# A change to a kernel

A Trainium2 kernel in Tile. Each change is traced through the code before it is run; then its result is given, and at the end why.

## The inputs

From the reference program:

~~~python
D_MODEL = 1024
BATCH = 1
SEQ = 256
DEPTH = 2
MEM_LEN = 256
D_RG = 1024
RG_BLOCKS = 4
RG_BLOCK = D_RG // RG_BLOCKS
RG_C = 8.0
CONV_W = 4
D_ML = 1024
ML_HEADS = 4
ML_HEAD_DIM = D_ML // ML_HEADS
ML_CHUNK = 128
D_XA = 1024
XA_HEADS = 4
XA_HEAD_DIM = D_XA // XA_HEADS
N_BRANCH = 3
N_IN = 2 * D_RG + 2 * D_ML + 2 * ML_HEADS + D_XA + N_BRANCH * D_MODEL
D_FF = 3584
N_EXPERTS = 8
TOP_K = 2
MOE_BLOCK = 128
N_DENSE = (DEPTH + 1) // 2
N_MOE = DEPTH // 2
EPS = 1e-6
DEPTH_2 = 1
GRID_W = 64
DILATED_GROUPS = ((128, 1), (512, 4), (2048, 16))
N_GROUPS_A = len(DILATED_GROUPS)
HEADS_PER_GROUP_A = 8
HEAD_DIM_A = 64
N_HEADS_A = N_GROUPS_A * HEADS_PER_GROUP_A
GROUP_WIDTH_A = HEADS_PER_GROUP_A * HEAD_DIM_A
A_QKV_WIDTH = 3 * N_HEADS_A * HEAD_DIM_A
BAND_BLK = 64
N_HEADS_B = 8
N_KV_B = 2
GQA_GROUP_B = N_HEADS_B // N_KV_B
HEAD_DIM_B = 128
B_Q_WIDTH = N_HEADS_B * HEAD_DIM_B
B_KV_WIDTH = N_KV_B * HEAD_DIM_B
ROPE_THETA = 10000.0
Q_BLOCK = 128
N_BRANCHES = 2
def setup_inputs(seed=0):
    out = dict(first_inputs(seed))
    for name, value in second_inputs(seed + 1).items():
        if name != "x":
            out[name + "_2"] = value
    return out
def setup_inputs(seed=0):
    import zlib
    import numpy as np
    out = dict(_drawn_inputs(seed))
    spreads = {}
    factors = {'rg_b_a': 8.0,
     'rg_b_x': 4.617,
     'ml_b_i': 64.0,
     'mem_norm_g': 7.066,
     'mix_norm_2': 6.999,
     'b_gate_2': 8.0,
     'q_norm_2': 8.0,
     'k_norm_2': 8.0,
     'ffn2_norm_2': 2.901}
    for name, (base, spread) in spreads.items():
        noise = np.random.default_rng([zlib.crc32(name.encode()), seed]).standard_normal(out[name].shape)
        drawn = base * np.exp(spread * noise) if base else spread * noise
        out[name] = jnp.asarray(drawn.astype(out[name].dtype))
    for name, factor in factors.items():
        out[name] = (out[name] * factor).astype(out[name].dtype)
    return out
~~~

## The kernel

This version passes the check below. Parts that the changes do not touch are left out, as marked.

~~~python
import math
from contextlib import ExitStack
import numpy as np
import concourse.bass as bass
import concourse.tile as tile
from concourse import mybir
F32 = mybir.dt.float32
F32R = mybir.dt.float32r
I32 = mybir.dt.int32
U32 = mybir.dt.uint32
AF = mybir.ActivationFunctionType
OP = mybir.AluOpType
AX = mybir.AxisListType
P = 128
T = 256
D = 1024
DK = D // P
# ... lines 18 to 21 left out
D_FF2 = 2816
# ... lines 23 to 28 left out
def _ws(w, cols=256):
# ... lines 30 to 62 left out
    at, n = {}, 0
# ... lines 64 to 68 left out
        at[name] = n
# ... lines 70 to 74 left out
    at, n = {}, 0
    for name, w in CST:
        at[name] = (n, w)
        n += w
    return at, n
def _constants():
    at, n = _cst_index()
# ... lines 82 to 94 left out
    row = (perm // 64).astype(np.float32)
    col = (perm % 64).astype(np.float32)
# ... lines 97 to 101 left out
    sel = np.zeros((4, 4, P), np.float32)
# ... lines 103 to 106 left out
def layout(x):
# ... lines 108 to 114 left out
    at, n = _prm_index()
    prm = np.zeros((P, n), np.float32)
    for name, w in PRM_L:
        for l in range(2):
# ... lines 119 to 123 left out
            prm[:, at[name, l]:at[name, l] + w] = v
    rp = np.concatenate([np.arange(0, P, 2), np.arange(1, P, 2)])
    for name, w in PRM_2:
        v = f[name].reshape(-1)
        if name in ("q_norm_2", "k_norm_2"):
# ... lines 129 to 135 stand in the diff
        w = f["w_in"][l]
        cols = np.concatenate([w[:, 0:4096], w[:, 4104:5128], w[:, 5128:8200]], 1)
        a[f"wz{l}"] = _ws(cols)
        a[f"wif{l}"] = _ws(w[:, 4096:4104], 8)
# ... lines 140 to 162 left out
    qk = pa[:, :2].transpose(0, 3, 2, 1, 4, 5).reshape(D, 3072)
    pv = pa[:, 2].reshape(D, 3, 2, 256).transpose(0, 2, 1, 3).reshape(D, 1536)
    gq = w[:, 4608:5632].reshape(D, 8, P)[:, :, rp].reshape(D, 1024)
    gk = w[:, 5632:5888].reshape(D, 2, P)[:, :, rp].reshape(D, 256)
# ... lines 167 to 173 left out
    bias = np.zeros((8, P, 2, 512), np.float32)
# ... lines 175 to 185 left out
class Step:
    def __init__(self, chunks, fn):
        self.chunks = chunks
        self.fn = fn
class Kernel:
    def __init__(self, tc, A, out, ctx):
        self.tc, self.nc, self.A, self.out = tc, tc.nc, A, out
        self.cst = ctx.enter_context(tc.tile_pool(name="cst", bufs=1))
        self.stream = ctx.enter_context(tc.tile_pool(name="stream", bufs=1))
        self.act = ctx.enter_context(tc.tile_pool(name="act", bufs=1))
        self.ps = ctx.enter_context(tc.tile_pool(name="ps", bufs=1, space=bass.MemoryType.PSUM))
        self.uid = 0
    def name(self, s):
        self.uid += 1
        return f"{s}_{self.uid}"
    def psum(self):
        return self.ps.tile([P, 512], F32, name=self.name("ps"), tag="ps", bufs=8)
# ... lines 203 to 209 stand in the diff
        nc = self.nc
        flat = [c for s in steps for c in s.chunks]
        st = pre or dict(dma=[], split=[], nd=0, ns=0)
        raw, split = st["dma"], st["split"]
# ... lines 214 to 222 left out
            hi = self.stream.tile([P, 2048], F32R, name=self.name("wh"), tag="wh", bufs=SPLIT_BUFS)
# ... lines 224 to 244 left out
    def mm3(self, out, lh, ll, rh, rl, first, last):
        mm = self.nc.tensor.matmul
        mm(out, lh, rh, start=first, stop=False)
        mm(out, lh, rl, start=False, stop=False)
        mm(out, ll, rh, start=False, stop=last)
    def tt(self, out, a, b, op=OP.mult):
        self.nc.vector.tensor_tensor(out=out, in0=a, in1=b, op=op)
    def stt(self, out, a, s, b, op0, op1):
        self.nc.vector.scalar_tensor_tensor(out, a, s, b, op0=op0, op1=op1)
    def ts(self, out, a, s1, s2=None, op0=OP.mult, op1=None):
        if op1 is None:
            self.nc.vector.tensor_scalar(out, a, s1, None, op0=op0)
        else:
            self.nc.vector.tensor_scalar(out, a, s1, s2, op0=op0, op1=op1)
    def actf(self, out, a, f, scale=1.0, bias=0.0, **kw):
        self.nc.scalar.activation(out, a, f, bias=bias, scale=scale, **kw)
    def split(self, src, hi, lo, scale=None):
        if scale is None:
            self.nc.scalar.copy(hi, src)
            self.tt(lo, src, hi.bitcast(F32), OP.subtract)
        else:
            self.actf(hi, src, AF.Identity, scale=scale)
            self.stt(lo, src, scale, hi.bitcast(F32), OP.mult, OP.subtract)
    def split2k(self, src, scale=None):
        hi, lo = self.t2k(F32R), self.t2k(F32R)
        self.split(src, hi, lo, scale)
        return hi, lo
# ... lines 272 to 280 left out
        for _ in range(3):
# ... lines 282 to 286 left out
    def rows(self, col):
        dg = self.t1k()
        for t in range(2):
            self.ts(dg[:, t * P:(t + 1) * P], self.ident, col[:, t:t + 1])
        p = self.psum()
        for t in range(2):
            self.nc.tensor.matmul(p[:, t * P:(t + 1) * P], self.ones, dg[:, t * P:(t + 1) * P],
                                  start=True, stop=True)
        return p[:, :T]
    def sumsq(self, m, src, acc):
        if m == 0:
            self.actf(acc, src, AF.Square)
        else:
            s = self.t1k()
            self.actf(s, src, AF.Square)
            self.tt(acc, acc, s, OP.add)
    def cols(self, acc, p, o=0):
        for t in range(2):
            self.nc.tensor.matmul(p[:, o + t:o + t + 1], acc[:, t * P:(t + 1) * P], self.ones[:, 0:1],
                                  start=True, stop=True)
    def rstd_cols(self, acc):
        p = self.psum()
        self.cols(acc, p)
# ... lines 310 to 316 stand in the diff
        hi, lo = w
        p = p or self.psum()
        for m in range(cols // P):
            for k in range(nk):
                o = k * cols + m * P
# ... lines 322 to 327 left out
    def fx(tiles, k):
        return tiles[k // 2][:, (k % 2) * T:(k % 2 + 1) * T]
    def zmm_tok(self, w, x):
        hi, lo = w
        p = self.psum()
        for t in range(2):
            for k in range(DK):
                xh = self.fx(x[0], k)[:, t * P:(t + 1) * P]
                xl = self.fx(x[1], k)[:, t * P:(t + 1) * P]
# ... lines 337 to 339 left out
    def prm(self, name, l=None, i=0, n=1, half=False):
        at = self.prm_at[name if l is None else (name, l)]
        return (self.prmh_t if half else self.prm_t)[:, at + i:at + i + n]
    def c(self, name):
        o, w = self.cst_at[name]
        return self.cst_t[:, o:o + w]
    def setup(self):
        nc, A = self.nc, self.A
        self.n_act = 37
        self.prm_at, npr = _prm_index()
        self.cst_at, ncs = _cst_index()
        self.X = self.cst.tile([P, DK, T], F32, name="X")
        self.memt = [self.t2k() for _ in range(4)]
        for j in range(4):
            nc.sync.dma_start(self.memt[j].rearrange("p (k t) -> p k t", k=2), A["mem"][:, 2 * j:2 * j + 2, :])
        nc.scalar.dma_start(self.X, A["x"])
        self.prm_t = self.cst.tile([P, npr], F32, name="prm")
# ... lines 357 to 363 stand in the diff
        self.rw = self.cst.tile([P, DK, 8], F32, name="rw")
        nc.gpsimd.dma_start(self.rw, A["rw"])
        self.ident = self.c("ident")
        self.ones = self.cst.tile([P, P], F32, name="ones")
        nc.vector.memset(self.ones, 1.0)
        self.onesr = self.cst.tile([P, P], F32R, name="onesr")
        nc.scalar.copy(self.onesr, self.ones)
        self.ones4 = self.cst.tile([4, T], F32, name="ones4")
# ... lines 372 to 392 left out
    def softplus(self):
# ... lines 394 to 396 left out
        self.actf(e, e, AF.Exp, scale=-1.0)
        self.log1p_exp_neg(e, o, (a, b))
        self.ts(a, lam, -1.0, 0.0, OP.mult, OP.max)
        self.tt(o, o, a, OP.add)
        self.m2sp = self.cst.tile([P, 16], F32, name="m2sp")
# ... lines 402 to 430 stand in the diff
    def mixer(self, l):
        nc, A = self.nc, self.A
        S = {}
        steps = []
        def step(chunks, fn):
# ... lines 436 to 454 stand in the diff
                    self.split(t[:, s], hi[:, s], lo[:, s], g[:, 2 * j + m:2 * j + m + 1])
# ... lines 456 to 471 stand in the diff
                S["mq", c] = self.split2k(self.zmm(w, S["h"]), 1.0 / 16)
            return step([wz(4, c)], fn)
        def gate(b, c):
            def fn(w):
                p = self.zmm(w, S["h"])
                g = self.t2k()
                for m in range(2):
                    s = slice(m * T, (m + 1) * T)
                    self.actf(g[:, s], p[:, s], AF.Tanh, scale=0.5,
                              bias=self.prm("b_merge", l, b * 8 + 2 * c + m, half=True))
                S["g", b, c] = g
            return step([wz(5 + b, c)], fn)
        def ogate(c):
            def fn(w):
                p = self.zmm(w, S["h"])
                S["o", c] = self.t2k()
                self.actf(S["o", c], p, AF.Tanh, scale=0.5)
            return step([wz(3, c)], fn)
        def xs(h):
# ... lines 491 to 508 left out
        def xt(h):
            def fn():
                e, dg = S.pop(("xe", h))
                S["xp", h] = self.split2k(self.transposed(e, dg))
            return step([], fn)
        def xv(h):
# ... lines 515 to 525 left out
        def branch(b, c, key, how):
            def fn(w):
# ... lines 528 to 533 left out
                else:
                    t = self.t2k()
                    self.stt(t, g, 1.0, p, OP.add, OP.mult)
                    self.tt(S["mg", c], S["mg", c], t, OP.add)
                    if how == "last":
# ... lines 539 to 554 stand in the diff
                p = self.zmm(w, S["h"])
                S["u", c] = self.split2k(p)
                y = conv(p, c, "conv_ml_w", "conv_ml_b")
                th = self.t2k()
                self.actf(th, y, AF.Tanh, scale=0.5)
                self.stt(y, th, 1.0, y, OP.add, OP.mult)
                S["c", c] = self.split2k(y)
            return step([wz(2, c)], fn)
        def axchunk(c):
            def fn(w):
                p = self.zmm(w, S["h"])
                y = conv(p, c, "conv_rg_w", "conv_rg_b")
                S["xc", c] = y
                S["xcs", c] = self.split2k(y)
            return step([wz(0, c)], fn)
        def ifgate():
# ... lines 571 to 604 stand in the diff
                ch, cl = S.pop(("c", h))
                uh, ul = S.pop(("u", h))
                for i, key in enumerate(("q", "k")):
                    p = self.psum()
# ... lines 609 to 616 left out
                for t in range(2):
                    for k in range(2):
                        o = (4 + k) * 256
                        s = slice(k * T + t * P, k * T + (t + 1) * P)
                        self.mm3(p[:, t * T:(t + 1) * T], uh[:, s], ul[:, s], hi[:, o:o + 256], lo[:, o:o + 256],
                                 k == 0, k == 1)
                S["v", h] = self.split2k(p)
# ... lines 624 to 633 stand in the diff
                for t in range(2):
                    for d in range(2):
                        o = d * T + t * P
                        s = slice(d * T, (d + 1) * T)
# ... lines 638 to 640 left out
                cm = self.c("cmask")
                for t in range(2):
                    s = slice(t * T, (t + 1) * T)
# ... lines 644 to 650 stand in the diff
            return step([], fn)
        def mn(h):
            def fn():
                wh, wl = S.pop(("w", h))
# ... lines 655 to 665 left out
                em = S.pop(("em", h))
# ... lines 667 to 670 left out
                self.tt(y.rearrange("p (m t) -> p m t", m=2), p.rearrange("p (m t) -> p m t", m=2),
                        den[:, None, :].to_broadcast([P, 2, T]))
                self.stt(y, S.pop(("o", h)), 1.0, y, OP.add, OP.mult)
# ... lines 674 to 689 stand in the diff
                    hi, lo = self.t2k(F32R), self.t2k(F32R)
                    for m in range(2):
                        s = slice(m * T, (m + 1) * T)
                        self.split(y[:, s], hi[:, s], lo[:, s], self.prm("ml_norm_g", l, 2 * h + m, half=True))
                    S["yml", h] = hi, lo
            return step([], fn)
        def rgw(cc):
            def fn(w):
                hi, lo = w
                for bl in range(2):
                    j = 2 * cc + bl
                    xh, xl = S.pop(("xcs", j))
                    th = []
                    for g, bn in enumerate(("rg_b_a", "rg_b_x")):
# ... lines 704 to 711 left out
                        for m in range(2):
                            s = slice(m * T, (m + 1) * T)
                            self.actf(t[:, s], p[:, s], AF.Tanh, scale=0.5,
                                      bias=self.prm(bn, l, 2 * j + m, half=True))
# ... lines 716 to 746 left out
        def aychunk(c):
# ... lines 748 to 758 left out
        def yrg(c):
            def fn():
                y = S.pop(("gel", c))
                self.stt(y, y, 0.5, S.pop(("hrg", c)), OP.mult, OP.mult)
                S["yrg", c] = self.split2k(y)
            return step([], fn)
        def wout(c, post):
            def fn(w):
                x = ([S["mgs", i][0] for i in range(4)], [S["mgs", i][1] for i in range(4)])
                p = self.zmm(w, x)
                self.tt(self.X_pair(c), self.X_pair(c), p.rearrange("p (m t) -> p m t", m=2), OP.add)
                for m in range(2):
                    post(2 * c + m)
# ... lines 772 to 794 stand in the diff
            for t in range(2):
                self.nc.tensor.matmul(p[:, m * T + t * P:m * T + (t + 1) * P], e[:, t * T + m * P:t * T + (m + 1) * P],
                                      dg[:, t * P:(t + 1) * P], start=True, stop=True)
        return p
    def ffn_post(self, g):
        S = {"h": ([], [])}
# ... lines 801 to 809 left out
    def norm_post(self, m):
        if m == 0:
            self.new_acc()
        self.sumsq(m, self.X[:, m, :], self.acc)
    def ffn(self, name, nff, S, alpha, post):
        A = self.A
# ... lines 816 to 828 stand in the diff
            self.tt(v(s), v(p1), rb)
            self.actf(th, s, AF.Tanh, scale=0.5)
            self.tt(v(u), v(p3), rb)
            self.stt(s, th, 1.0, s, OP.add, OP.mult)
# ... lines 833 to 837 left out
        def down(m, h):
            def fn(w):
                if h == 0:
                    S["pd"] = self.psum()
                self.zmm(w, H, nk=nk, cols=P, koff=h * nk, first=h == 0, last=h == 1, p=S["pd"])
                if h == 1:
                    x = self.X[:, m, :]
                    self.stt(x, S.pop("pd")[:, :T], alpha, x, OP.mult, OP.add)
                    post(m)
            return Step([A[name + "w2"][2 * m + h][:, :nk * P]], fn)
# ... lines 848 to 855 stand in the diff
    def moe_post(self):
        S = {"xg": []}
        g = self.prm("norm_ffn_g", 1, 0, 8)
# ... lines 859 to 866 left out
    def moe_route(self, S):
        nc = self.nc
        R = {}
        rs = self.rstd_cols(self.acc)
# ... lines 871 to 880 left out
        mk = self.cst.tile([P, 16], F32, name="mk")
# ... lines 882 to 904 left out
        tri = self.c("tri")
# ... lines 906 to 912 left out
        mc = self.cst.tile([1, 1], F32, name="mc")
# ... lines 914 to 917 left out
        gs = self.cst.tile([P, 2, 16], F32R, name="gs")
# ... lines 919 to 922 left out
        xh = [[self.t2k(F32R) for _ in range(2)] for _ in range(2)]
        xl = [[self.t2k(F32R) for _ in range(2)] for _ in range(2)]
# ... lines 925 to 934 left out
        nc, A = self.nc, self.A
        S = {}
# ... lines 937 to 970 left out
                        nc.tensor.matmul(p[:, T:T + 16], s, R["gs"][:, t, :], start=t == 0, stop=t == 1)
# ... lines 972 to 1003 left out
            def fn():
                h = S.pop(("hm", e, f))
                p = self.psum()
                for k in range(4):
                    nc.tensor.transpose(p[:, k * P:(k + 1) * P], h[:, k * P:(k + 1) * P], self.ident)
                S["ht", e, f] = self.split2k(p, 0.5)
# ... lines 1010 to 1038 left out
        seq = [prep(0)]
# ... lines 1040 to 1056 left out
    def second_start(self):
        g = self.prm("final_norm_g", None, 0, 8)
        rs = self.rstd_rows(self.acc)
        for j in range(4):
            t = self.t2k()
            self.tt(t.rearrange("p (k t) -> p k t", k=2), self.X_pair(j), rs[:, None, :].to_broadcast([P, 2, T]))
            for m in range(2):
                k = 2 * j + m
# ... lines 1065 to 1081 stand in the diff
                    self.split(q, hi[:, :T], lo[:, :T], 0.125)
# ... lines 1083 to 1102 stand in the diff
            def fn():
                b = [self.t2k() for _ in range(2)]
                for t in range(2):
                    nc.gpsimd.dma_start(b[t], A["bias2"][h, :, t * 512:(t + 1) * 512])
# ... lines 1107 to 1110 left out
                for t in range(2):
                    p = self.psum()
                    q = slice(t * P, (t + 1) * P)
                    k = slice(T + t * P, T + (t + 1) * P)
                    self.mm3(p[:, :T], hi[r, q], lo[r, q], hi[r, T:], lo[r, T:], True, True)
# ... lines 1116 to 1122 stand in the diff
                    self.actf(e, e, AF.Exp, bias=mx[:, t:t + 1], accum_out=sm[:, t:t + 1])
                    es.append(e)
                S["e", h] = es, self.softmax_t(None, sm, 2)
            return Step([], fn)
        def dt(h):
            def fn():
                es, dg = S.pop(("e", h))
                p0, p1 = self.psum(), self.psum()
# ... lines 1131 to 1143 left out
        def dv(h):
            hp, off = h // 2, 64 * (h % 2)
            r = slice(off, off + 64)
            def fn():
# ... lines 1148 to 1161 left out
                if h % 4 == 0:
                    S["oa", hp // 2] = self.t2k(F32R), self.t2k(F32R)
                hi, lo = S["oa", hp // 2]
                s = slice((hp % 2) * T, (hp % 2 + 1) * T)
# ... lines 1166 to 1172 stand in the diff
            v = lambda t: t.rearrange("p (m t) -> p m t", m=2)
# ... lines 1174 to 1209 stand in the diff
                qh, ql = S["gq", c]
                kh, kl = S["gk"]
                p = self.psum()
                for t in range(2):
# ... lines 1214 to 1227 left out
        def gt(h):
            def fn():
                e, dg = S.pop(("ge", h))
                S["gp", h] = self.split2k(self.transposed(e, dg))
            return Step([], fn)
        def gpv(h):
            hk = h // 4
            def fn():
# ... lines 1236 to 1243 left out
                    S["ob", h // 2] = self.t2k(F32R), self.t2k(F32R)
                hi, lo = S["ob", h // 2]
                s = slice((h % 2) * T, (h % 2 + 1) * T)
                self.split(p[:, :T], hi[:, s], lo[:, s])
# ... lines 1248 to 1258 stand in the diff
        def branch(b, c):
            def fn(w):
                n = 4 if b == 0 else 8
                key = "oa" if b == 0 else "ob"
# ... lines 1263 to 1273 left out
        def wout(c, post):
            def fn(w):
                x = tuple([S["mgs", i][j] for i in range(4)] for j in range(2))
                p = self.zmm(w, x)
                self.tt(self.X_pair(c), self.X_pair(c), p.rearrange("p (m t) -> p m t", m=2), OP.add)
                for m in range(2):
                    post(2 * c + m)
            return Step([A["wo2"][c]], fn)
        def pipe(s, t, v, heads, fill):
# ... lines 1283 to 1285 left out
            for i in range(n):
# ... lines 1287 to 1289 left out
                out += fill[:k]
                fill = fill[k:]
                if 0 <= i - 1 < len(heads):
                    out.append(t(heads[i - 1]))
# ... lines 1294 to 1305 stand in the diff
    def finish(self):
        nc = self.nc
        rs = self.rstd_rows(self.acc)
        g = self.prm("final_norm_2", None, 0, 8)
# ... lines 1310 to 1313 left out
    def load_mem(self):
        self.memt = [self.t2k() for _ in range(4)]
# ... lines 1316 to 1318 left out
    def build(self, upto=99):
        nc = self.nc
        self.setup()
        st = lambda f: Step([], f)
        def first_norm():
# ... lines 1324 to 1337 stand in the diff
            hold = {}
            def route():
                hold.update(self.moe_route(S))
            steps += [st(route)] + self.moe_pass(hold, 0, None)
# ... lines 1342 to 1347 left out
            steps = []
        if upto > 4:
            def again():
                for m in range(DK):
                    self.norm_post(m)
                self.second_start()
# ... lines 1354 to 1362 stand in the diff
            steps += self.ffn("f2", D_FF2, f2, 0.5, self.norm_post)
        self.run(steps)
        if upto > 7:
# ... lines 1366 to 1368 left out
def hybrid_stack(tc, A, out, upto=99):
    with ExitStack() as ctx:
        Kernel(tc, A, out, ctx).build(upto)
def kernel(**inputs):
# ... lines 1373 to 1378 left out
    A = {k: nc.dram_tensor(f"in_{k}", v.shape, _mybir.dt.from_np(v.dtype), kind="ExternalInput").ap()
# ... lines 1380 to 1389 left out
~~~

## The check

Each version is built for the chip and then run in the instruction-level simulator with its race detector on. The run must end, and the outputs must be finite and agree with the reference within bounds. A version can fail by a data race, a semaphore race, a deadlock, NaN or inf, wrong values, a read of memory that it has not written, or a refusal by the build. The simulator fills memory that was never written with NaN and refuses most reads of bytes that still belong to an earlier tile. Tile gives a tile its slot at its first write; tiles of one tag take their slots in the order in which the code first writes them, while other ready work may be reordered; a deadlock over slots is found when the kernel is built.

## Change 1, to the kernel above

~~~diff
--- before.py
+++ after.py
@@ -129,7 +129,7 @@
             v = v[rp]
         prm[:, at[name]:at[name] + w] = _feat(v)
     a["prm"] = prm
-    a["bif"] = np.stack([f["ml_b_i"][0], f["ml_b_f"][0], f["ml_b_i"][1], f["ml_b_f"][1]], 1).copy()
+    a["bif"] = np.tile(np.concatenate([f["ml_b_i"], f["ml_b_f"]], 1).reshape(1, 16), (P, 1))
     a["rb"] = np.tile(f["router_b"][0][None], (P, 1))
     a["rw"] = np.ascontiguousarray(f["router_w"][0].reshape(DK, P, 8).transpose(1, 0, 2))
     for l in range(2):
@@ -203,7 +203,7 @@
     def t2k(self, dt=F32):
         return self.act.tile([P, 512], dt, name=self.name("a"), tag="a", bufs=self.n_act)
     def t1k(self, dt=F32):
-        return self.act.tile([P, 256], dt, name=self.name("b"), tag="b", bufs=6)
+        return self.act.tile([P, 256], dt, name=self.name("b"), tag="b", bufs=12)
     def small(self, n, dt=F32):
         return self.act.tile([P, n], dt, name=self.name("s"), tag=f"s{n}", bufs=8 if n <= 16 else 3)
     def run(self, steps, keep=0, pre=None):
@@ -310,7 +310,7 @@
         return self.rsqrt(p[:, :2], 2, 1.0 / D)
     def rstd_rows(self, acc):
         p = self.rows(self.rstd_cols(acc))
-        r = self.act.tile([P, T], F32, name=self.name("rs"), tag="rs", bufs=3)
+        r = self.t1k()
         self.nc.scalar.copy(r, p)
         return r
     def zmm(self, w, x, nk=DK, cols=256, koff=0, first=True, last=True, p=None, mo=0):
@@ -357,7 +357,7 @@
         nc.gpsimd.dma_start(self.prm_t, A["prm"])
         self.cst_t = self.cst.tile([P, ncs], F32, name="cstt")
         nc.gpsimd.dma_start(self.cst_t, A["cst"])
-        self.bif = self.cst.tile([4, 4], F32, name="bif")
+        self.bif = self.cst.tile([P, 16], F32, name="bif")
         nc.gpsimd.dma_start(self.bif, A["bif"])
         self.rb = self.cst.tile([P, 8], F32, name="rb")
         nc.gpsimd.dma_start(self.rb, A["rb"])
@@ -402,29 +402,27 @@
         self.m4sp = self.cst.tile([P, 16], F32, name="m4sp")
         self.ts(self.m2sp, o, -2.0)
         self.ts(self.m4sp, o, -4.0)
-    def norm_scaled(self, g, src=None):
-        rs = self.rstd_rows(self.acc)
+    def norm_scaled(self, g, rs):
         hs, ls = [], []
         for j in range(4):
             t = self.t2k()
-            self.tt(t.rearrange("p (k t) -> p k t", k=2), (src or self.X_pair)(j),
-                    rs[:, None, :].to_broadcast([P, 2, T]))
+            self.tt(t.rearrange("p (k t) -> p k t", k=2), self.X_pair(j), rs[:, None, :].to_broadcast([P, 2, T]))
             hi, lo = self.t2k(F32R), self.t2k(F32R)
             for m in range(2):
                 s = slice(m * T, (m + 1) * T)
                 self.split(t[:, s], hi[:, s], lo[:, s], g[:, 2 * j + m:2 * j + m + 1])
             hs.append(hi)
             ls.append(lo)
-        return hs, ls, rs
+        return hs, ls
     def X_pair(self, j):
         return self.X[:, 2 * j:2 * j + 2, :]
     def new_acc(self):
-        self.acc = self.act.tile([P, T], F32, name=self.name("acc"), tag="acc", bufs=2)
+        self.acc = self.t1k()
         return self.acc
     def softmax_t(self, p, sums, n):
         r = self.small(n)
         self.nc.vector.reciprocal(r, sums)
-        dg = self.act.tile([P, n * P], F32, name=self.name("dg"), tag="dg", bufs=2)
+        dg = self.t1k()
         for i in range(n):
             self.ts(dg[:, i * P:(i + 1) * P], self.ident, r[:, i:i + 1])
         return dg
@@ -436,19 +434,10 @@
             return Step(chunks, fn)
         wz = lambda i, c: A[f"wz{l}"][4 * i + c]
         def mem_prep():
-            acc = self.act.tile([P, T], F32, name=self.name("acc"), tag="acc", bufs=2)
-            if l == 0:
-                for m in range(DK):
-                    self.sumsq(m, self.fx(self.memt, m), acc)
-                rs = self.rstd_rows(acc)
-                self.rs_mem = self.cst.tile([P, T], F32, name="rsmem")
-                nc.vector.tensor_copy(self.rs_mem, rs)
             g = self.prm("mem_norm_g", l, 0, 8)
             hs, ls = [], []
             for j in range(4):
                 t = self.memt[j]
-                self.tt(t.rearrange("p (k t) -> p k t", k=2), t.rearrange("p (k t) -> p k t", k=2),
-                        self.rs_mem[:, None, :].to_broadcast([P, 2, T]))
                 hi, lo = self.t2k(F32R), self.t2k(F32R)
                 for m in range(2):
                     s = slice(m * T, (m + 1) * T)
@@ -456,16 +445,42 @@
                 hs.append(hi)
                 ls.append(lo)
             S["mem"] = (hs, ls)
+            if l == 0:
+                self.macc = self.t1k()
+                for m in range(DK):
+                    self.sumsq(m, self.fx(self.memt, m), self.macc)
+        def mem_norm():
+            self.mcol = self.cst.tile([P, 2], F32, name="mcol")
+            self.ts(self.mcol, self.rstd_cols(self.macc), 1.0)
+        def mem_rows():
+            self.mrow = self.cst.tile([P, T], F32, name="mrow")
+            nc.scalar.copy(self.mrow, self.rows(self.mcol))
+        def x_cols():
+            self.xcol = self.rstd_cols(self.acc)
+        def x_rows():
+            self.xrow = self.t1k()
+            nc.scalar.copy(self.xrow, self.rows(self.xcol))
         def x_norm():
-            hs, ls, _ = self.norm_scaled(self.prm("norm_mix_g", l, 0, 8))
-            S["h"] = (hs, ls)
+            S["h"] = self.norm_scaled(self.prm("norm_mix_g", l, 0, 8), self.xrow)
         def kvk(c):
             def fn(w):
-                S["mk", c] = self.split2k(self.zmm(w, S["mem"]))
+                S["mk", c] = self.zmm(w, S["mem"])
             return step([A[f"wkv{l}"][c]], fn)
+        def kvk2(c):
+            def fn():
+                p, t = S["mk", c], self.t2k()
+                self.tt(t.rearrange("p (m t) -> p m t", m=2), p.rearrange("p (m t) -> p m t", m=2),
+                        self.mrow[:, None, :].to_broadcast([P, 2, T]))
+                S["mk", c] = self.split2k(t)
+            return step([], fn)
         def kvv(c):
             def fn(w):
-                S["mv", c] = self.split2k(self.zmm_tok(w, S["mem"]))
+                p = self.zmm_tok(w, S["mem"])
+                hi, lo = self.t2k(F32R), self.t2k(F32R)
+                for t in range(2):
+                    s = slice(t * T, (t + 1) * T)
+                    self.split(p[:, s], hi[:, s], lo[:, s], self.mcol[:, t:t + 1])
+                S["mv", c] = hi, lo
             return step([A[f"wkv{l}"][4 + c]], fn)
         def qxa(c):
             def fn(w):
@@ -539,16 +554,13 @@
                         S["mgs", c] = self.split2k(S["mg", c], 0.5)
             return step([A[f"wbr{l}"][4 * b + c]], fn)
         def conv(p, c, wn, bn):
-            up = self.act.tile([P, 2, T + 3], F32, name=self.name("up"), tag="up", bufs=2)
-            nc.gpsimd.memset(up[:, :, 0:3], 0.0)
-            nc.scalar.copy(up[:, :, 3:], p.rearrange("p (m t) -> p m t", m=2))
             y = self.t2k()
             for m in range(2):
                 f = 2 * c + m
-                o = y[:, m * T:(m + 1) * T]
-                self.actf(o, up[:, m, 0:T], AF.Identity, scale=self.prm(wn, l, 4 * f), bias=self.prm(bn, l, f))
-                for t in range(1, 4):
-                    self.stt(o, up[:, m, t:T + t], self.prm(wn, l, 4 * f + t), o, OP.mult, OP.add)
+                x, o = p[:, m * T:(m + 1) * T], y[:, m * T:(m + 1) * T]
+                self.actf(o, x, AF.Identity, scale=self.prm(wn, l, 4 * f + 3), bias=self.prm(bn, l, f))
+                for d in range(1, 4):
+                    self.stt(o[:, d:], x[:, :T - d], self.prm(wn, l, 4 * f + 3 - d), o[:, d:], OP.mult, OP.add)
             return y
         def uchunk(c):
             def fn(w):
@@ -571,34 +583,56 @@
             def fn(w):
                 hi, lo = w
                 p = self.psum()
-                for g in range(2):
+                for t in range(2):
                     for k in range(DK):
-                        o = k * 8 + g * 4
-                        self.mm3(p[:4, g * T:(g + 1) * T], hi[:, o:o + 4], lo[:, o:o + 4],
-                                 self.fx(S["h"][0], k), self.fx(S["h"][1], k), k == 0, k == DK - 1)
-                r = self.act.tile([4, 8, T], F32, name=self.name("row"), tag="row", bufs=1)
-                ig, fg, e, a, b, lf, R, em = (r[:, i, :] for i in range(8))
-                self.actf(ig, p[:4, :T], AF.Identity, bias=self.bif[:, 2 * l:2 * l + 1])
-                self.actf(fg, p[:4, T:], AF.Identity, bias=self.bif[:, 2 * l + 1:2 * l + 2])
+                        xh = self.fx(S["h"][0], k)[:, t * P:(t + 1) * P]
+                        xl = self.fx(S["h"][1], k)[:, t * P:(t + 1) * P]
+                        self.mm3(p[:, t * 8:t * 8 + 8], xh, xl, hi[:, k * 8:k * 8 + 8], lo[:, k * 8:k * 8 + 8],
+                                 k == 0, k == DK - 1)
+                z = self.small(16)
+                for t in range(2):
+                    self.tt(z[:, t * 8:t * 8 + 8], p[:, t * 8:t * 8 + 8], self.bif[:, l * 8:l * 8 + 8], OP.add)
+                zv = z.rearrange("p (t g) -> p t g", t=2)
+                ig, fg = zv[:, :, 0:4], zv[:, :, 4:8]
+                w = self.small(40)
+                v3 = lambda i: w[:, i * 8:i * 8 + 8].rearrange("p (t g) -> p t g", t=2)
+                e, a, b, lf = (v3(i) for i in range(4))
                 self.actf(e, fg, AF.Abs)
                 self.actf(e, e, AF.Exp, scale=-1.0)
                 self.log1p_exp_neg(e, lf, (a, b))
                 self.stt(lf, fg, 0.0, lf, OP.min, OP.subtract)
-                B = fg
-                nc.vector.tensor_tensor_scan(B, self.ones4, lf, 0.0, op0=OP.mult, op1=OP.add)
-                self.tt(ig, ig, B, OP.subtract)
-                nc.vector.tensor_tensor_scan(R, self.ones4, ig, 0.0, op0=OP.mult, op1=OP.max)
-                self.tt(em, B, R, OP.add)
+                S["ig"], S["lf"] = ig, w[:, 24:32]
+            return step([A[f"wif{l}"][0]], fn)
+        def ifcum():
+            def fn():
+                lf = S["lf"]
+                p = self.psum()
+                tri = self.c("tri")
+                nc.tensor.matmul(p[:, 0:4], tri, lf[:, 0:4], start=True, stop=True)
+                nc.tensor.matmul(p[:, 4:8], self.ones, lf[:, 0:4], start=True, stop=False)
+                nc.tensor.matmul(p[:, 4:8], tri, lf[:, 4:8], start=False, stop=True)
+                B, q = self.small(8), self.small(8)
+                self.tt(B, p[:, :8], lf, OP.add)
+                self.tt(q.rearrange("p (t g) -> p t g", t=2), S.pop("ig"), B.rearrange("p (t g) -> p t g", t=2),
+                        OP.subtract)
+                S["B"], S["ps"] = B, q
+            return step([], fn)
+        def ifrows():
+            def fn():
+                p = self.psum()
+                for i, x in enumerate((S["ps"], S.pop("B"))):
+                    for t in range(2):
+                        o = i * T + t * P
+                        nc.tensor.transpose(p[:4, o:o + P], x[:, t * 4:t * 4 + 4], self.ident)
+                r = self.t2k()
+                R, em = r[:4, :T], r[:4, T:]
+                nc.vector.tensor_tensor_scan(R, self.ones4, p[:4, :T], 0.0, op0=OP.mult, op1=OP.max)
+                self.tt(em, p[:4, T:], R, OP.add)
                 self.actf(em, em, AF.Exp, scale=-1.0)
                 self.ts(em, em, 3e38, None, OP.min)
                 self.ts(R, R, -1.0)
                 S["row"] = r
-                p2 = self.psum()
-                for t in range(2):
-                    nc.tensor.transpose(p2[:, t * 4:t * 4 + 4], ig[:, t * P:(t + 1) * P], self.ident[:4, :4])
-                S["ps"] = self.small(8)
-                nc.vector.tensor_copy(S["ps"], p2[:, :8])
-            return step([A[f"wif{l}"][0]], fn)
+            return step([], fn)
         def mq(h):
             def fn(w):
                 hi, lo = w
@@ -624,10 +658,8 @@
             return step([A[f"wml{l}"][h]], fn)
         def ms(h):
             def fn():
-                p2, p3 = self.psum(), self.psum()
-                for i, (p, r) in enumerate(((p2, 6), (p3, 7))):
-                    nc.tensor.matmul(p[:, :T], self.c("sel")[:4, h * P:(h + 1) * P], S["row"][:, r, :],
-                                     start=True, stop=True)
+                p2 = self.psum()
+                nc.tensor.matmul(p2, self.c("sel")[:4, h * P:(h + 1) * P], S["row"][:4, :], start=True, stop=True)
                 qh, ql = S.pop(("q", h))
                 kh, kl = S.pop(("k", h))
                 p = self.psum()
@@ -644,7 +676,7 @@
                     self.stt(arg[:, s], p2[:, :T], S["ps"][:, t * 4 + h:t * 4 + h + 1], cm[:, s], OP.add, OP.min)
                 self.actf(arg, arg, AF.Exp)
                 em = self.t1k()
-                nc.scalar.copy(em, p3[:, :T])
+                nc.scalar.copy(em, p2[:, T:])
                 self.tt(arg, arg, p)
                 S["w", h] = self.split2k(arg)
                 S["em", h] = em
@@ -674,16 +706,20 @@
                 S["y2", h] = y
                 sq = self.t2k()
                 self.actf(sq, y, AF.Square)
-                self.tt(sq[:, :T], sq[:, :T], sq[:, T:], OP.add)
-                if h == 0:
-                    S["ssml"] = self.psum()
-                self.cols(sq, S["ssml"], 2 * h)
+                S["sq", h] = self.t1k()
+                self.tt(S["sq", h], sq[:, :T], sq[:, T:], OP.add)
             return step([], fn)
-        def mnorm():
-            def fn():
-                r = self.rsqrt(S.pop("ssml")[:, :8], 8, 0.25 / 256)
-                for h in range(4):
-                    pr = self.rows(r[:, 2 * h:2 * h + 2])
+        def mc(h):
+            def fn():
+                p = self.psum()
+                self.cols(S.pop(("sq", h)), p)
+                S["rml", h] = self.small(2)
+                self.ts(S["rml", h], self.rsqrt(p[:, :2], 2, 0.25 / 256), 1.0)
+            return step([], fn)
+        def mnorm(h):
+            def fn():
+                if True:
+                    pr = self.rows(S.pop(("rml", h)))
                     y = S.pop(("y2", h))
                     self.tt(y.rearrange("p (m t) -> p m t", m=2), y.rearrange("p (m t) -> p m t", m=2),
                             pr[:, None, :].to_broadcast([P, 2, T]))
@@ -772,23 +808,29 @@
             return step([A[f"wo{l}"][c]], fn)
         def plain(f):
             return step([], f)
-        seq = [plain(mem_prep), kvk(0), plain(x_norm)]
-        seq += [kvk(c) for c in range(1, 4)] + [kvv(c) for c in range(4)]
         def free_mem():
             S.pop("mem")
-        seq += [plain(free_mem)] + [qxa(c) for c in range(4)]
-        seq += [xs(0), gate(2, 0), xs(1), gate(2, 1), xt(0), xs(2), gate(2, 2), xt(1), xv(0), xs(3), gate(2, 3),
-                xt(2), xv(1), ogate(0), xt(3), xv(2), ogate(1), xv(3), ogate(2), ogate(3)]
-        seq += [ifgate()] + [branch(2, c, "yxa", "first") for c in range(4)]
-        seq += [uchunk(c) for c in range(4)]
-        seq += [mq(0), gate(1, 0), mq(1), ms(0), gate(1, 1), mq(2), ms(1), mn(0), gate(1, 2), mq(3), ms(2), mn(1),
-                gate(1, 3), ms(3), mn(2), axchunk(0), mn(3), axchunk(1), mnorm(), axchunk(2), axchunk(3)]
-        seq += [branch(1, 0, "yml", "mid"), branch(1, 1, "yml", "mid"), rgw(0), branch(1, 2, "yml", "mid"),
-                rgw(1), branch(1, 3, "yml", "mid"), rgscan()]
-        seq += [aychunk(0), yrg(0), aychunk(1), yrg(1), aychunk(2), yrg(2), aychunk(3), yrg(3)]
-        seq += [gate(0, c) for c in range(4)]
-        seq += [branch(0, c, "yrg", "last") for c in range(4)]
-        return seq, wout
+        seq = []
+        if l == 0:
+            seq += [plain(mem_prep), kvk(0), plain(mem_norm), kvk(1), plain(mem_rows), kvk2(0), kvk2(1), plain(x_cols),
+                    kvk(2), kvk2(2), plain(x_rows), kvk(3), kvk2(3), plain(x_norm)]
+        else:
+            seq += [kvk(0), kvk2(0), plain(x_cols), kvk(1), kvk2(1), plain(x_rows), kvk(2), kvk2(2), plain(x_norm),
+                    kvk(3), kvk2(3)]
+        seq += [kvv(c) for c in range(4)] + [plain(free_mem)] + [qxa(c) for c in range(4)]
+        seq += [xs(0), axchunk(0), xs(1), xt(0), axchunk(1), xs(2), xt(1), xv(0), axchunk(2), xs(3), xt(2), xv(1),
+                axchunk(3), xt(3), xv(2), gate(2, 0), xv(3)]
+        seq += [rgw(0), gate(2, 1), rgw(1), branch(2, 0, "yxa", "first"), aychunk(0), branch(2, 1, "yxa", "first"),
+                gate(2, 2), rgscan(), aychunk(1), yrg(0), yrg(1), branch(2, 2, "yxa", "first"), aychunk(2), yrg(2),
+                gate(2, 3), aychunk(3), yrg(3), ifgate(), branch(2, 3, "yxa", "first"), ifcum()]
+        seq += [uchunk(0), ifrows(), ogate(0), gate(0, 0),
+                uchunk(1), mq(0), ogate(1), branch(0, 0, "yrg", "mid"),
+                uchunk(2), mq(1), ms(0), ogate(2), gate(0, 1), branch(0, 1, "yrg", "mid"),
+                uchunk(3), mq(2), ms(1), mn(0), ogate(3), gate(0, 2), mc(0), branch(0, 2, "yrg", "mid"),
+                mq(3), ms(2), mn(1), gate(0, 3), mc(1), mnorm(0), ms(3), mn(2), branch(0, 3, "yrg", "mid"),
+                mc(2), mnorm(1), gate(1, 0), mn(3), gate(1, 1), mnorm(2), mc(3), gate(1, 2), mnorm(3), gate(1, 3)]
+        seq += [branch(1, c, "yml", "last") for c in range(4)]
+        return seq, wout, mem_prep
     def transposed(self, e, dg):
         p = self.psum()
         for m in range(2):
@@ -816,13 +858,17 @@
         H = ([], [])
         n = nff // 256
         seq = []
-        def rs():
-            S["rs"] = self.rstd_rows(self.acc)
+        def cols():
+            S["col"] = self.rstd_cols(self.acc)
+        def rows():
+            S["rs"] = self.t1k()
+            self.nc.scalar.copy(S["rs"], self.rows(S["col"]))
         def up1(w):
             S["p1"] = self.zmm(w, S["h"])
         def up3(w):
-            p3 = self.zmm(w, S["h"])
-            p1 = S.pop("p1")
+            S["p3"] = self.zmm(w, S["h"])
+        def mid():
+            p1, p3 = S.pop("p1"), S.pop("p3")
             v = lambda t: t.rearrange("p (m t) -> p m t", m=2)
             rb = S["rs"][:, None, :].to_broadcast([P, 2, T])
             s, th, u = self.t2k(), self.t2k(), self.t2k()
@@ -848,8 +894,11 @@
         for j in range(n):
             seq.append(Step([A[name + "w1"][j]], up1))
             if j == 0:
-                seq.append(Step([], rs))
+                seq.append(Step([], cols))
             seq.append(Step([A[name + "w3"][j]], up3))
+            if j == 0:
+                seq.append(Step([], rows))
+            seq.append(Step([], mid))
         for m in range(DK):
             seq += [down(m, 0), down(m, 1)]
         return seq
@@ -1065,17 +1114,33 @@
                 self.actf(self.X[:, k, :].rearrange("p (r c a) -> p r c a", r=4, c=4),
                           t[:, m * T:(m + 1) * T].rearrange("p (a c r) -> p r c a", c=4, r=4),
                           AF.Identity, scale=g[:, k:k + 1])
-    def mixer2(self):
+    def mixer2(self, S):
         nc, A = self.nc, self.A
-        S = {}
         win = A["win2"]
-        self.tt_ = None
-        def x_norm():
-            hs, ls, _ = self.norm_scaled(self.prm("mix_norm_2", None, 0, 8))
-            S["h"] = (hs, ls)
+        def x_cols():
+            S["col"] = self.small(2)
+            self.ts(S["col"], self.rstd_cols(self.acc), 1.0)
+        def x_rows():
+            S["rs"] = self.t1k()
+            nc.scalar.copy(S["rs"], self.rows(S["col"]))
+        def scaled(p):
+            t = self.t2k()
+            self.tt(t.rearrange("p (m t) -> p m t", m=2), p.rearrange("p (m t) -> p m t", m=2),
+                    S["rs"][:, None, :].to_broadcast([P, 2, T]))
+            return t
+        def scaled_tok(p, r=True):
+            hi = self.t2k(F32R if r else F32)
+            lo = self.t2k(F32R) if r else None
+            for t in range(2):
+                s = slice(t * T, (t + 1) * T)
+                if r:
+                    self.split(p[:, s], hi[:, s], lo[:, s], S["col"][:, t:t + 1])
+                else:
+                    self.actf(hi[:, s], p[:, s], AF.Identity, scale=S["col"][:, t:t + 1])
+            return (hi, lo) if r else hi
         def qk(hp, g):
             def fn(w):
-                p = self.zmm(w, S["h"])
+                p = scaled(self.zmm(w, S["h"]))
                 q, k = p[:, :T], p[:, T:]
                 if g == 0:
                     hi, lo = self.t2k(F32R), self.t2k(F32R)
@@ -1083,20 +1148,19 @@
                     self.split(k, hi[:, T:], lo[:, T:])
                     S["qk", hp, g] = hi, lo
                 else:
-                    t = self.t2k()
-                    self.actf(t[:, :T], q, AF.Identity, scale=0.125)
-                    nc.scalar.copy(t[:, T:], k)
-                    S["qk", hp, g] = t
+                    self.ts(q, q, 0.125)
+                    S["qk", hp, g] = p
             return Step([win[hp * 3 + g]], fn)
-        def vv(hpp, g):
-            def fn(w):
-                p = self.zmm_tok(w, S["h"])
-                if g == 0:
-                    S["v", hpp, g] = self.split2k(p)
-                else:
-                    S["v", hpp, g] = self.t2k()
-                    nc.scalar.copy(S["v", hpp, g], p)
+        def vv(hpp, g, now=True):
+            def fn(w):
+                S["v", hpp, g] = self.zmm_tok(w, S["h"])
+                if now:
+                    S["v", hpp, g] = scaled_tok(S["v", hpp, g], g == 0)
             return Step([win[12 + hpp * 3 + g]], fn)
+        def vvs(hpp, g):
+            def fn():
+                S["v", hpp, g] = scaled_tok(S["v", hpp, g], g == 0)
+            return Step([], fn)
         def ds(h):
             hp, off = h // 2, 64 * (h % 2)
             r = slice(off, off + 64)
@@ -1116,7 +1180,7 @@
                     for g in (1, 2):
                         x = S["qk", hp, g]
                         nc.tensor.matmul(p[:, T + (g - 1) * P:T + g * P], x[r, q], x[r, k], start=True, stop=True)
-                    e = self.t2k()
+                    e = b[t]
                     nc.vector.tensor_tensor_reduce(out=e, in0=p, in1=b[t], op0=OP.add, op1=OP.max, scale=1.0,
                                                    scalar=-3e38, accum_out=mx[:, t:t + 1])
                     self.ts(mx[:, t:t + 1], mx[:, t:t + 1], -1.0)
@@ -1166,7 +1230,7 @@
                 self.split(p[r, :T], hi[r, s], lo[r, s])
             return Step([], fn)
         def rope(p, g):
-            a, b, c = self.t2k(), self.t2k(), self.t2k()
+            a, b = self.t2k(), self.t2k()
             self.actf(a, p, AF.Identity, scale=g)
             nc.scalar.copy(b[0:64], a[64:128])
             nc.scalar.copy(b[64:128], a[0:64])
@@ -1174,36 +1238,44 @@
             self.tt(v(a), v(a), self.c("cos")[:, None, :].to_broadcast([P, 2, T]))
             self.tt(v(b), v(b), self.c("sin")[:, None, :].to_broadcast([P, 2, T]))
             self.tt(a, a, b, OP.add)
-            self.actf(c, p, AF.Square)
-            return a, c
+            self.actf(p, p, AF.Square)
+            return a, p
         def gk():
             def fn(w):
-                p = self.zmm(w, S["h"])
-                a, sq = rope(p, self.prm("k_norm_2"))
-                pc = self.psum()
+                S["gk"], S["gksq"] = rope(scaled(self.zmm(w, S["h"])), self.prm("k_norm_2"))
+            return Step([win[22]], fn)
+        def gk2():
+            def fn():
+                pc, sq = self.psum(), S.pop("gksq")
                 for j in range(2):
                     self.cols(sq[:, j * T:(j + 1) * T], pc, 2 * j)
-                r = self.rsqrt(pc[:, :4], 4, 1.0 / 128)
+                S["gkc"] = self.rsqrt(pc[:, :4], 4, 1.0 / 128)
+            return Step([], fn)
+        def gk3():
+            def fn():
+                a, r = S["gk"], S.pop("gkc")
                 for j in range(2):
                     s = slice(j * T, (j + 1) * T)
                     self.tt(a[:, s], a[:, s], self.rows(r[:, 2 * j:2 * j + 2]))
                 S["gk"] = self.split2k(a)
-            return Step([win[22]], fn)
+            return Step([], fn)
         def gv():
             def fn(w):
-                S["gv"] = self.split2k(self.zmm_tok(w, S["h"]))
+                S["gv"] = scaled_tok(self.zmm_tok(w, S["h"]))
             return Step([win[23]], fn)
         def gq(c):
             def fn(w):
-                p = self.zmm(w, S["h"])
-                a, sq = rope(p, self.prm("q_norm_2"))
-                pc = self.psum()
+                a, S["gqsq", c] = rope(scaled(self.zmm(w, S["h"])), self.prm("q_norm_2"))
+                S["gq", c] = self.split2k(a)
+            return Step([win[18 + c]], fn)
+        def gq2(c):
+            def fn():
+                pc, sq = self.psum(), S.pop(("gqsq", c))
                 for j in range(2):
                     self.cols(sq[:, j * T:(j + 1) * T], pc, 2 * j)
                 S["gs", c] = self.small(4)
                 self.ts(S["gs", c], self.rsqrt(pc[:, :4], 4, 1.0 / 128), 128.0 ** -0.5)
-                S["gq", c] = self.split2k(a)
-            return Step([win[18 + c]], fn)
+            return Step([], fn)
         def gs(h):
             c, j, hk = h // 2, h % 2, h // 4
             def fn():
@@ -1248,11 +1320,10 @@
             return Step([], fn)
         def gate(b, c):
             def fn(w):
-                p = self.zmm(w, S["h"])
-                g = self.t2k()
+                g = scaled(self.zmm(w, S["h"]))
                 for m in range(2):
                     s = slice(m * T, (m + 1) * T)
-                    self.actf(g[:, s], p[:, s], AF.Tanh, scale=0.5,
+                    self.actf(g[:, s], g[:, s], AF.Tanh, scale=0.5,
                               bias=self.prm("b_gate_2", None, b * 8 + 2 * c + m, half=True))
                 S["g", b, c] = g
             return Step([win[24 + 4 * b + c]], fn)
@@ -1294,12 +1365,15 @@
                 if 0 <= i - 2 < len(heads):
                     out.append(v(heads[i - 2]))
             return out
-        seq = [Step([], x_norm)]
-        seq += [qk(0, g) for g in range(3)] + [qk(1, g) for g in range(3)] + [vv(0, g) for g in range(3)]
-        seq += pipe(ds, dt, dv, range(4), [qk(2, g) for g in range(3)] + [qk(3, g) for g in range(3)]
-                    + [vv(1, g) for g in range(3)])
-        seq += pipe(ds, dt, dv, range(4, 8), [gk(), gv()] + [gq(c) for c in range(4)])
-        seq += pipe(gs, gt, gpv, range(8), [gate(0, c) for c in range(4)] + [branch(0, c) for c in range(4)]
+        seq = [vv(0, 0, False), Step([], x_cols), vv(0, 1, False), Step([], x_rows), vvs(0, 0), vvs(0, 1), vv(0, 2)]
+        seq += [qk(0, g) for g in range(3)]
+        seq += pipe(ds, dt, dv, range(2), [qk(1, g) for g in range(3)])
+        seq += pipe(ds, dt, dv, range(2, 4), [qk(2, g) for g in range(3)])
+        seq += [vv(1, g) for g in range(3)]
+        seq += pipe(ds, dt, dv, range(4, 6), [qk(3, g) for g in range(3)])
+        seq += pipe(ds, dt, dv, range(6, 8), [gk(), gv(), gk2(), gq(0), gk3()])
+        seq += [gq2(0), gq(1), gq2(1), gq(2), gq2(2), gq(3), gq2(3)]
+        seq += pipe(gs, gt, gpv, range(8), [f(0, c) for c in range(4) for f in (gate, branch)]
                     + [gate(1, c) for c in range(4)])
         seq += [branch(1, c) for c in range(4)]
         return seq, wout
@@ -1324,14 +1398,14 @@
             for m in range(DK):
                 self.norm_post(m)
         steps = [st(first_norm)]
-        seq, wout = self.mixer(0)
+        seq, wout, _ = self.mixer(0)
         f0, post0 = self.ffn_post(self.prm("norm_ffn_g", 0, 0, 8))
         steps += seq + [wout(c, post0) for c in range(4)]
         if upto > 1:
             ff = self.ffn("f0", D_FF, f0, 1.0, self.norm_post)
-            steps += ff[:-16] + [st(self.load_mem)] + ff[-16:]
+            seq, wout, prep = self.mixer(1)
+            steps += ff[:-16] + [st(self.load_mem)] + ff[-16:-6] + [st(prep)] + ff[-6:]
         if upto > 2:
-            seq, wout = self.mixer(1)
             S, post = self.moe_post()
             steps += seq + [wout(c, post) for c in range(4)]
         if upto > 3:
@@ -1354,9 +1428,10 @@
                 for m in range(DK):
                     post1(m)
             f1, post1 = self.ffn_post(self.prm("ffn1_norm_2", None, 0, 8))
-            steps += [st(again)] + self.ffn("f1", D_FF2, f1, 0.5, self.norm_post)
+            hm, postm = self.ffn_post(self.prm("mix_norm_2", None, 0, 8))
+            steps += [st(again)] + self.ffn("f1", D_FF2, f1, 0.5, postm)
         if upto > 5:
-            seq, wout = self.mixer2()
+            seq, wout = self.mixer2(hm)
             f2, post2 = self.ffn_post(self.prm("ffn2_norm_2", None, 0, 8))
             steps += seq + [wout(c, post2) for c in range(4)]
         if upto > 6:
~~~

### Trace

1. The hunks, in order.
- `bif` becomes a [128,16] constant, and its tile follows.
- Tag "b" goes from 6 to 12 slots. It takes over `rs`, `acc` and `dg`, whose own tags vanish.
- `norm_scaled` takes `rs`; `mem_prep` no longer normalises; `mcol` and `mrow` are new constants; `kvk2` and `kvv` scale afterwards.
- `conv` drops tag "up" and reads PSUM directly.
- `ifgate` is split into `ifgate`, `ifcum` and `ifrows`. Tag "row" goes, and `r` is now a `t2k` (tag "a").
- `ms` uses one bank for R and em. `mnorm` is per head, with `mc(h)` before it.
- The mixer sequence is reordered; `mem_prep` for layer 1 moves into the ffn.
- ffn is split into `cols`, `rows` and `mid`.
- `mixer2` takes raw h, scales afterwards, and is reordered.
- `build` follows. `self.n_act = 37` does not change.

2. Space. Tag "b" adds 6 × 1 KiB. Removed are `rs` 3 KiB, `acc` 2 KiB, `dg` 2 × 1 KiB (n = 2 at the printed call), `up` about 4 KiB and `row` 8 KiB. The total shrinks.

3. `conv`: is the tap right? Before, tap t read `up[t:T+t]`, that is x[i+t-3] with weight t. Now d = 3-t: `o[:, d:]` gains `x[:, :T-d]` times weight 3-d, and d = 0 uses weight 3. These are equal, with zeros for i < d. One tensor input is in PSUM and the other in SBUF; the Trainium skill's page on PSUM allows VectorE one PSUM tensor input. Legal.

4. Memory normalisation. k is feature-major, so `mrow` scales its columns; v is token-major, so `mcol[:, t]` scales its partitions. `mem_norm` and `mem_rows` precede `kvk2(0)` in layer 0, and both tiles are constants for layer 1. `load_mem` refills `memt` before `prep`. The values agree.

5. `ifcum`: three matmuls share a bank in one quadrant set. `p[:, 0:4]` starts and stops; then `p[:, 4:8]` starts (clearing the bank's bits but not its data) and accumulates with `start=False`. The first group is finished by then, so nothing is lost. If `tri` is strictly triangular, adding `lf` gives the inclusive cumulative sum; its values are not printed.

6. `ms`: `matmul(p2, ..., S["row"][:4, :])` writes 512 fp32 columns, one bank. The two halves are R and em, as `ifrows` writes them. Consistent.

7. Layer-1 `prep` inside the ffn. H holds 14 pairs, 28 "a" slots, and `memt` holds 4: 32. Each j adds 2 and then releases `memt[j]`: 34/33, 35/34, 36/35, 37/36. It fits 37 exactly.

8. The mixer sequence must be counted in tag "a" in the same way. First the rule is calibrated on the old order at `ms(1)`: h 8, mg 4, o 4, u and c of head 3 4, v0 and w0 4, v1 2, q2 k2 v2 6, two gates 2, `arg` 1, w1 2. That is 37. The matmuls of a later step may run before an earlier split gets its slot, because they write only PSUM; this frees q1 and k1. The passing order therefore sits exactly at the limit under this count.

9. New order, after `branch(2, 3)`: h 8 (needed until `gate(1, 3)`), yrg 8 (needed until `branch(0, 3)`), mg 4 = 20. `uchunk(0)` adds 4, `r` 1, `ogate(0)` 1, `gate(0, 0)` 1: 27. `uchunk(1)`: 31. `mq(0)` frees c and u and adds six: 33. `ogate(1)` adds 1 and `branch(0, 0)` consumes its gate: 33.

10. `uchunk(2)`: u 35, y 36, th 37, th released 36, c hi 37, and c lo needs a 38th. Is this already stuck? `mq(1)`'s q, k and v matmuls read c1 and u1 and write three PSUM banks, so they can go ahead and release four tiles. Not stuck here. `v` of `mq(1)` gets room once `ms(0)`'s score matmul releases q0 and k0.

11. `ms(0)`: h 8, yrg 8, mg 4, r 1, o 2, v0 2, q1 k1 v1 6, u2 c2 4, `arg` 1 = 36; w hi 37, w lo needs one more. The run-ahead needs `ogate(2)`, `gate(0,1)`, `branch(0,1)`, `uchunk(3)` and `mq(2)` q and k: six banks of eight, none depending on a blocked tile. c2 is released and work goes on, if the scheduler reaches that far.

12. `ms(1)`, after `uchunk(3)` and `mq(2)`. Take the most favourable case: `ms(1)`'s scores have released q1 and k1, and `mn(0)`'s matmuls have run ahead and released w0 and v0. Live in tag "a": h 8, yrg 8, mg 4, `r` 1 (read until `ms(3)`), o0 o1 o2 3, v1 2, u3 c3 4, q2 k2 v2 6, `arg` 1. The sum is 37. `S["w", h] = self.split2k(arg)` must now first write w1 hi, and no slot is free.

13. What could release one?
- u3 and c3 are read by `mq(3)`, and q2 and k2 by `ms(2)`. Both come after `mc(0), branch(0, 2, "yrg", "mid")`.
- `mc(0)` allocates `p = self.psum()`, first written by `self.cols(S.pop(("sq", h)), p)`. That needs `S["sq", 0]`, made in `mn(0)` from `sq = self.t2k()` and y, both tag "a" and both after w1 in code order.
- Tag "ps" is also first written in code order, so the banks of `branch(0, 2)`, `mq(3)` and `ms(2)` cannot be written before `mc(0)`'s.
- o0 is released by the blocked part of `mn(0)`, v1 by `mn(1)`, which needs w1, and yrg by `branch(0, 3)`, later still. mg, h and `r` are held longer.

The wait closes on itself: w1 waits for a slot, every slot waits for w1 or for steps behind `mc(0)`, and `mc(0)` waits for tiles behind w1. The old order had no such PSUM step between, and neither `r` nor yrg was in tag "a" at that time.

14. Does a left-out line change the count? The lines of `branch` that make mg, and part of `mq`, are not printed. The count takes one tile per mg and a pair each for q and k, the values that gave exactly 37 in step 8.

15. Remaining places. In `mixer2`, `e = b[t]` is elementwise in place, with one PSUM input. `rope` squares `p`, now an SBUF tile from `scaled`, after its last other read. `vv(0, 0, False)` keeps its result in a bank until `vvs`. The q/k scale, the v scale and the gate scale all use S["col"] or S["rs"] after they are written. No value fault is seen.

16. Weighing. The slot cycle in the mixer does not depend on timing: even with every favourable release, w1 needs two slots beyond 37. It would be met at the build, before any value is computed. The residue of doubt lies in unprinted lines that hold or release "a" tiles. The forecast is a deadlock over the slots of tag "a".

Verdict before the run: it deadlocks (chance of passing: 27 in 100).

### Result

The version deadlocked.

~~~text
DeadlockException: Deadlock detected!
Tile a_446_3462 (needed by I-3464, InstTensorCopy from kernel.py::263) is waiting for a slot of tag 'a' of pool 'act' (bufs=37); all of that tag's slots are held by a_256_1862, a_267_1982, a_279_2122, a_280_2123, a_281_2127, a_282_2128, a_287_2186, a_294_2252, a_295_2253, a_307_2378, a_308_2379, a_319_2519, a_334_2609, a_339_2670, a_371_2917, a_397_3105, a_398_3106, a_409_3190, a_424_3363, a_425_3364, a_428_3379, a_429_3380, a_434_3402, a_435_3403, a_437_3419, a_438_3420, a_440_3436, a_441_3437, a_444_3455, a_77_517, a_78_518, a_80_525, a_81_526, a_83_533, a_84_534, a_86_541, a_87_542.
Tile wh_497_3800 (needed by I-3802, InstTensorCopy from kernel.py::225) is waiting for a slot of tag 'wh' of pool 'stream' (bufs=3); all of that tag's slots are held by wh_459_3552, wh_468_3630, wh_473_3688.
Tile w_499_3804 (needed by I-3805, InstDMACopy from kernel.py::218) is waiting for a slot of tag 'w' of pool 'stream' (bufs=4); all of that tag's slots are held by w_456_3499, w_461_3556, w_470_3634, w_475_3692.
If the tiles on a line above must be live at the same time, raise bufs= for their tag or give some of them another tag.
  line 1457, in kernel: with _tile.TileContext(nc) as tc:
~~~

## Trying a fix

Steps 12 and 13 found it: a_446_3462, copied at line 263, is w1 hi in `ms(1)`, and the 37 named holders are step 12's sum. The repair must release the eight yrg tiles before `uchunk(2)`, so `branch(0, 3)` moves there.

~~~diff
--- before.py
+++ after.py
@@ -825,8 +825,9 @@
                 gate(2, 3), aychunk(3), yrg(3), ifgate(), branch(2, 3, "yxa", "first"), ifcum()]
         seq += [uchunk(0), ifrows(), ogate(0), gate(0, 0),
-                uchunk(1), mq(0), ogate(1), branch(0, 0, "yrg", "mid"),
-                uchunk(2), mq(1), ms(0), ogate(2), gate(0, 1), branch(0, 1, "yrg", "mid"),
-                uchunk(3), mq(2), ms(1), mn(0), ogate(3), gate(0, 2), mc(0), branch(0, 2, "yrg", "mid"),
-                mq(3), ms(2), mn(1), gate(0, 3), mc(1), mnorm(0), ms(3), mn(2), branch(0, 3, "yrg", "mid"),
+                uchunk(1), mq(0), ogate(1), branch(0, 0, "yrg", "mid"), gate(0, 1), branch(0, 1, "yrg", "mid"),
+                gate(0, 2), branch(0, 2, "yrg", "mid"), gate(0, 3), branch(0, 3, "yrg", "mid"),
+                uchunk(2), mq(1), ms(0), ogate(2),
+                uchunk(3), mq(2), ms(1), mn(0), ogate(3), mc(0),
+                mq(3), ms(2), mn(1), mc(1), mnorm(0), ms(3), mn(2),
                 mc(2), mnorm(1), gate(1, 0), mn(3), gate(1, 1), mnorm(2), mc(3), gate(1, 2), mnorm(3), gate(1, 3)]
         seq += [branch(1, c, "yml", "last") for c in range(4)]
~~~

In plain code order the branches now peak near 35 tiles, and the later peak is 36 at `mq(2)`: h 8, mg 4, r 1, o 3, v0 w0 4, head 1 six, head 2 six, u3 c3 4. Run-ahead is no longer needed there. No tile is added. Risks are temporaries in left-out lines, and the rest of the change, such as layer 1 at exactly 37 and `mixer2`, which this deadlock may have hidden. Chance of passing: 73 in 100.

The patched version passed the check.

The run bears out that releasing yrg earlier ends the deadlock with 37 slots; the patched version was not run on a chip. The patch cures the fault. It gives up `gate(0, 1)` to `branch(0, 3)` as filler between the later head steps.

"The repair must release the eight yrg tiles before `uchunk(2)`" is false: w1 was two slots short, so a larger `self.n_act` is another place to mend. No run tested that alone.

## Why change 1 failed

The deciding rule comes from the stated check: tiles of one tag are first written in code order, so a tile that waits for a slot holds back every later tile of its tag. A full tag becomes a deadlock when each release lies behind such a tile.

Before the change, yrg was made only after the heads, and the gate rows had the tag "row" of their own. The count then reached 37 with both halves of w1 included and v0 and w0 still held. The failing order needs 39 with v0 and w0 already released.

On a chip. The build stops while the instructions are being ordered, so no program exists and nothing reaches a chip.

The trace in hindsight. Steps 12 and 13 decided it: the list of 37 and the closed wait hold.

False: step 13, "The old order had no such PSUM step between". The old `mn(0)`, between `ms(1)` and `mq(3)`, took `S["ssml"] = self.psum()` and wrote it from `sq`, also made after w1.

False: step 13, "mg, h and `r` are held longer", as to `r`. Its last reader is `ms(3)`, which the sequence puts before `branch(0, 3)`. `ms(3)` is still behind `mc(0)`, so the cycle stands.

Steps 8 and 14 lean on unprinted parts of `branch` and `mq`; the holders fit one tile per mg. The failing run stopped before layer 1 and `mixer2`. The patch changes the sequence of `mixer`, which both layers use, but leaves layer 1's `prep` and `mixer2` as they were. It passes with 37 slots, which bears out that step 7's prep fits and that step 15's places hold no fault for the check.

To carry over. When a change reorders steps or moves a buffer into a shared tag, count the live tiles of that tag at each first write. Where the count passes `bufs`, check whether every release waits, directly or through the in-order first writes of any tag, PSUM's included, for the blocked tile.
